# A change to a kernel

A Trainium2 kernel in Tile. Each change is traced through the code before it is run; then its result is given, and at the end why.

## The inputs

From the reference program:

~~~python
D_MODEL = 1024
BATCH = 1
SEQ = 512
DEPTH = 1
CHUNK = 64
Q_BLOCK = 128
D_FF = 2816
FFN_RES_WEIGHT = 0.5
ADA_SUBLAYERS = 3
ADA_WIDTH = ADA_SUBLAYERS * 3 * D_MODEL
MLA_HEADS = 8
MLA_Q_RANK = 256
MLA_KV_RANK = 128
MLA_NOPE = 64
MLA_ROPE = 32
MLA_V = 64
ROPE_THETA = 10000.0
CA_HEADS = 8
CA_HEAD_DIM = 64
CA_LEFT_CHUNKS = 8
CA_BAND = CA_LEFT_CHUNKS + 1
MAX_REL_DIST = 256
CA_WIDTH = CA_HEADS * CA_HEAD_DIM
MLA_OUT_WIDTH = MLA_HEADS * MLA_V
W_IN_COLS = MLA_Q_RANK + MLA_KV_RANK + MLA_ROPE + 3 * CA_WIDTH + 2 * D_MODEL
EPS = 1e-6
NEG_INF = -1e30
kernel_name = "hybrid_mla_chunkattn_macaron_adaln"
_drawn_inputs = setup_inputs
def setup_inputs(seed: int = 0) -> dict:
    key = jax.random.key(seed)
    ks = jax.random.split(key, 24)
    L, D = DEPTH, D_MODEL
    def w(k, shape, fan_in, mult=1.0):
        return jax.random.normal(k, shape, jnp.float32) * (mult * fan_in ** -0.5)
    def gain(k, shape):
        return 1.0 + 0.1 * jax.random.normal(k, shape, jnp.float32)
    offsets = jax.random.randint(ks[2], (BATCH, 1), 0, 64, dtype=jnp.int32) * CHUNK
    positions = offsets + jnp.arange(SEQ, dtype=jnp.int32)[None, :]
    return {
        "x": jax.random.normal(ks[0], (BATCH, SEQ, D), jnp.float32),
        "c": jax.random.normal(ks[1], (BATCH, D), jnp.float32),
        "positions": positions,
        "w_ada": w(ks[3], (L, D, ADA_WIDTH), D),
        "b_ada": 0.1 * jax.random.normal(ks[4], (L, ADA_WIDTH), jnp.float32),
        "ffn1_norm": gain(ks[5], (L, D)),
        "ffn1_w_in": w(ks[6], (L, D, 2 * D_FF), D),
        "ffn1_w_out": w(ks[7], (L, D_FF, D), D_FF),
        "mix_norm": gain(ks[8], (L, D)),
        "w_in": w(ks[9], (L, D, W_IN_COLS), D),
        "mla_q_norm": gain(ks[10], (L, MLA_Q_RANK)),
        "mla_w_uq": w(ks[11], (L, MLA_Q_RANK, MLA_HEADS * (MLA_NOPE + MLA_ROPE)), MLA_Q_RANK),
        "mla_kv_norm": gain(ks[12], (L, MLA_KV_RANK)),
        "mla_w_ukv": w(ks[13], (L, MLA_KV_RANK, MLA_HEADS * (MLA_NOPE + MLA_V)), MLA_KV_RANK),
        "rel_bias": 0.5 * jax.random.normal(ks[14], (L, 2 * MAX_REL_DIST + 1, CA_HEADS), jnp.float32),
        "w_branch_a": w(ks[15], (L, MLA_OUT_WIDTH, D), MLA_OUT_WIDTH),
        "w_branch_b": w(ks[16], (L, CA_WIDTH, D), CA_WIDTH),
        "w_out": w(ks[17], (L, D, D), D),
        "ffn2_norm": gain(ks[18], (L, D)),
        "ffn2_w_in": w(ks[19], (L, D, 2 * D_FF), D),
        "ffn2_w_out": w(ks[20], (L, D_FF, D), D_FF),
        "final_norm": gain(ks[21], (D,)),
    }
def setup_inputs(seed=0):
    import zlib
    import numpy as np
    out = dict(_drawn_inputs(seed))
    spreads = {}
    factors = {'mix_norm': 2.803, 'mla_q_norm': 8.0, 'mla_kv_norm': 3.27}
    for name, (base, spread) in spreads.items():
        noise = np.random.default_rng([zlib.crc32(name.encode()), seed]).standard_normal(out[name].shape)
        drawn = base * np.exp(spread * noise) if base else spread * noise
        out[name] = __import__('jax').numpy.asarray(drawn.astype(out[name].dtype))
    for name, factor in factors.items():
        out[name] = (out[name] * factor).astype(out[name].dtype)
    return out
~~~

## The kernel

This version passes the check below.

~~~python
import math
from contextlib import ExitStack
import numpy as np
import concourse.bass as bass
import concourse.tile as tile
from concourse import mybir
from concourse.masks import make_identity
F32 = mybir.dt.float32
F32R = mybir.dt.float32r
I32 = mybir.dt.int32
AF = mybir.ActivationFunctionType
ALU = mybir.AluOpType
AX = mybir.AxisListType
PSUM = bass.MemoryType.PSUM
P = 128
S = 512
D = 1024
NT = S // P
KT = D // P
FF = 2816
NF = FF // P
F0 = 3
HEADS = 8
NOPE, ROPE = 64, 32
QD = NOPE + ROPE
HROPE = ROPE // 2
LAT = 256 + 128 + 32
EPS = 1e-6
BIG = 1e30
MLA_SCALE = QD ** -0.5
CA_SCALE = 64 ** -0.5
COL_FFN1, COL_MIX, COL_FFN2, COL_Q, COL_KV, COL_C = 0, 8, 16, 24, 26, 27
COL_B = 35
EARLY = 2
NCOL = COL_B + 72
def split_bits(value, bits, parts):
    out = []
    for _ in range(parts - 1):
        _, e = math.frexp(value)
        q = 2.0 ** (e - bits)
        piece = math.floor(value / q) * q
        out.append(piece)
        value -= piece
    out.append(float(np.float32(value)))
    return out
class Head:
    def __init__(self, blk, h, scores, mask, v, out):
        self.blk, self.nc, self.h, self.scores_into, self.mask, self.out = blk, blk.nc, h, scores, mask, out
        self.probs = blk.sc4((P, 10 * P))
        self.st = blk.stat()
        self.v = v
        self.offs = [P * (qi * (qi + 1) // 2) for qi in range(NT)]
        self.pts = {}
    def scores(self, qi):
        nc = self.nc
        n, o = (qi + 1) * P, self.offs[qi]
        s = self.blk.bank("s")
        self.scores_into(s, qi, n)
        p = self.probs[:, o:o + n]
        low, tot, inv = (self.st[:, 4 * qi + i:4 * qi + i + 1] for i in range(3))
        nc.vector.tensor_tensor_reduce(
            p, s[:, :n], self.mask[:, (NT - 1 - qi) * P:], 1.0, 3.0e38, ALU.add, ALU.min, low)
        nc.scalar.activation(p, p, AF.Exp, scale=-1.0, bias=low, accum_out=tot)
        nc.vector.reciprocal(inv, tot)
        nc.vector.tensor_scalar(p, p, inv, None, op0=ALU.mult)
    def turn(self, kb):
        nc = self.nc
        n = (NT - kb) * P
        pt = self.blk.bank("t")
        for i, qi in enumerate(range(kb, NT)):
            o = self.offs[qi] + kb * P
            nc.tensor.transpose(pt[:, i * P:(i + 1) * P], self.probs[:, o:o + P], self.blk.ident)
        pair = self.blk.slot([P, 2, 512], F32R, "pt")
        ph, pl = pair[:, 0], pair[:, 1]
        nc.scalar.copy(ph[:, :n], pt[:, :n])
        nc.vector.tensor_tensor(pl[:, :n], pt[:, :n], ph[:, :n].bitcast(F32), op=ALU.subtract)
        self.pts[kb] = ph, pl
    def values(self, kb):
        mm = self.nc.tensor.matmul
        if kb == 0:
            self.vs = self.blk.v_parts(self.v, self.h)
            self.o = self.blk.bank("o")
        n = (NT - kb) * P
        for i, part in enumerate(self.pts[kb]):
            mm(self.o[:, kb * P:], self.vs[:, kb], part[:, :n], start=kb == 0 and i == 0, stop=kb == NT - 1 and i == 1)
    def finish(self):
        nc, blk, h = self.nc, self.blk, self.h
        o32, b = blk.o32[:, h // 2 % 2], (h % 2) * 64
        main, rest = slice(b, b + 64), slice(64 - b, 128 - b)
        nc.scalar.copy(o32[main], self.o[rest])
        nc.vector.tensor_tensor(o32[main], self.o[main], o32[main], op=ALU.add)
        if h % 2:
            self.out.append(blk.slot([P, 2, S], F32R, "o_hl"))
            blk.split(o32, self.out[-1][:, 0], self.out[-1][:, 1])
class Fill:
    def __init__(self, ahead):
        self.jobs, self.ready, self.run, self.ahead = [], [], None, ahead
    def add(self, prepare, run):
        self.jobs.append((prepare, run))
    def look(self, n):
        while self.jobs and len(self.ready) < n:
            prepare, run = self.jobs.pop(0)
            self.ready.append((run, prepare()))
    def __call__(self, n):
        while n > 0:
            if self.run is None:
                self.look(1)
                if not self.ready:
                    return
                run, units = self.ready.pop(0)
                self.run = run(units)
                self.look(self.ahead)
            try:
                next(self.run)
                n -= 1
            except StopIteration:
                self.run = None
    def drain(self):
        self(1 << 30)
class Block:
    def __init__(self, tc, io, ctx):
        self.tc, self.nc, self.io = tc, tc.nc, io
        nc = self.nc
        self.fix = ctx.enter_context(tc.tile_pool(name="fix", bufs=1))
        self.ring = ctx.enter_context(tc.tile_pool(name="ring", bufs=3))
        self.main = ctx.enter_context(tc.tile_pool(name="main", bufs=NF))
        self.ps = ctx.enter_context(tc.tile_pool(name="ps", bufs=2, space=PSUM))
        fix = self.fix
        self.x = fix.tile([P, NT, D], F32, tag="x16", name="x_sb")
        dram = ctx.enter_context(tc.tile_pool(name="dram", bufs=1, space=bass.MemoryType.DRAM))
        self.x_home = [dram.tile([P, D], F32, name=f"x_home{t}") for t in range(NT)]
        self.hH = fix.tile([P, KT, S], F32R, name="h_hi")
        self.hL = fix.tile([P, KT, S], F32R, name="h_lo")
        self.ident = fix.tile([P, P], F32, name="ident")
        self.ones = fix.tile([P, P], F32R, name="ones")
        self.cols = fix.tile([P, NCOL], F32, name="cols_sb")
        self.cact = fix.tile([P, KT], F32, name="cact")
        self.neghalf = fix.tile([P, 4], F32, name="neghalf")
        self.scale = [fix.tile([P, KT], F32, name=f"scale{i}") for i in range(3)]
        self.shift = [fix.tile([P, KT], F32, name=f"shift{i}") for i in range(3)]
        self.cos = fix.tile([P, NT, HROPE], F32, name="cos_sb")
        self.sin = fix.tile([P, NT, HROPE], F32, name="sin_sb")
        self.ss = fix.tile([P, NT, 2], F32, name="ss")
        self.rstd = fix.tile([P, NT], F32, name="rstd")
        make_identity(nc, self.ident)
        nc.gpsimd.memset(self.ones.bitcast(F32), 1.0)
        nc.gpsimd.memset(self.neghalf, -0.5)
    def bank(self, tag):
        return self.ps.tile([P, 512], F32, tag=tag, name="ps_" + tag, bufs={"mm": 3, "o": 1}.get(tag, 2))
    def slot(self, shape, dtype, name):
        return self.main.tile(list(shape), dtype, tag="slot", name=name, bufs=NF)
    def sc4(self, shape=(P, D), dtype=F32):
        return self.ring.tile(list(shape), dtype, tag="sc4", name="sc4")
    def raw(self, n, src):
        t = self.ring.tile([P, n], F32, tag="raw", name="raw", bufs=4)
        self.nc.sync.dma_start(t, src)
        return t
    def split(self, src, hi, lo, low_engine=None):
        nc = self.nc
        nc.scalar.copy(hi, src)
        (low_engine or nc.vector).tensor_tensor(lo, src, hi.bitcast(F32), op=ALU.subtract)
    def unit(self, n, src, low_engine=None, store=None):
        raw = self.raw(n, src)
        if store:
            hi, lo = (store([P, n], F32R, "w" + p) for p in "hl")
        else:
            hi = self.ring.tile([P, n], F32R, tag="wh", name="wh")
            lo = self.ring.tile([P, n], F32R, tag="wl", name="wl")
        self.split(raw, hi, lo, low_engine or self.low_engine)
        return hi, lo
    def mm3(self, ps, lhs, rhs, start, stop):
        (lh, ll), (rh, rl) = lhs, rhs
        mm = self.nc.tensor.matmul
        mm(ps, lh, rh, start=start, stop=False)
        mm(ps, lh, rl, start=False, stop=False)
        mm(ps, ll, rh, start=False, stop=stop)
    def rsqrt(self, out, mean):
        nc = self.nc
        n = mean.shape[-1]
        nc.gpsimd.tensor_tensor(out, mean, self.neghalf[:, :n], op=ALU.pow)
    def square_half(self, t, hf, junk):
        self.nc.scalar.activation(
            junk, self.x[:, t, hf * 512:(hf + 1) * 512], AF.Square,
            scale=1.0 / 32.0, accum_out=self.ss[:, t, hf:hf + 1])
    def token_rstd(self, t):
        nc = self.nc
        nc.vector.tensor_scalar(self.ss[:, t, 0:1], self.ss[:, t, 0:1], EPS, None, op0=ALU.add)
        nc.vector.tensor_tensor(self.ss[:, t, 0:1], self.ss[:, t, 0:1], self.ss[:, t, 1:2], op=ALU.add)
        self.rsqrt(self.rstd[:, t:t + 1], self.ss[:, t, 0:1])
    def norm_token(self, t, which, xn):
        nc = self.nc
        nc.vector.tensor_scalar(xn, self.x[:, t], self.rstd[:, t:t + 1], None, op0=ALU.mult)
        h32 = xn.rearrange("p (k c) -> p k c", k=KT)
        for g in range(2):
            pt = self.bank("t")
            for j in range(4):
                nc.tensor.transpose(pt[:, j * P:(j + 1) * P], xn[:, (4 * g + j) * P:(4 * g + j + 1) * P], self.ident)
            for j in range(4):
                k = 4 * g + j
                sc, sh = self.scale[which][:, k:k + 1], self.shift[which][:, k:k + 1]
                if j == 0:
                    nc.vector.tensor_scalar(h32[:, k], pt[:, j * P:(j + 1) * P], sc, sh, op0=ALU.mult, op1=ALU.add)
                else:
                    nc.scalar.activation(h32[:, k], pt[:, j * P:(j + 1) * P], AF.Identity, scale=sc, bias=sh)
        ts = slice(t * P, (t + 1) * P)
        self.split(h32, self.hH[:, :, ts], self.hL[:, :, ts])
    def ada_step(self, acc, j, w, first=False):
        if first:
            self.nc.vector.tensor_scalar(acc, w, self.cact[:, j:j + 1], None, op0=ALU.mult)
        else:
            self.nc.vector.scalar_tensor_tensor(acc, w, self.cact[:, j:j + 1], acc, op0=ALU.mult, op1=ALU.add)
    def ada_columns(self, acc, vec):
        nc = self.nc
        res = self.ring.tile([P, KT], F32, tag="adac", name="adac", bufs=2)
        for g in range(0, KT, 4):
            pt = self.bank("t")
            for j in range(4):
                nc.tensor.transpose(pt[:, j * P:(j + 1) * P], acc[:, (g + j) * P:(g + j + 1) * P], self.ident)
            nc.vector.tensor_reduce(res[:, g:g + 4], pt.rearrange("p (j c) -> p j c", j=4), axis=AX.X, op=ALU.add)
        b = COL_B + KT * vec
        nc.vector.tensor_tensor(res, res, self.cols[:, b:b + KT], op=ALU.add)
        return res
    def ada_rows(self, acc, out):
        nc = self.nc
        hi, lo = self.sc4(dtype=F32R), self.sc4(dtype=F32R)
        self.split(acc, hi, lo)
        for hf in range(2):
            cs = slice(hf * 512, (hf + 1) * 512)
            ps = self.bank("t")
            nc.tensor.matmul(ps, self.ones, hi[:, cs], start=True, stop=False)
            nc.tensor.matmul(ps, self.ones, lo[:, cs], start=False, stop=True)
            nc.scalar.mul(out[:, cs], ps, 0.5)
    def ada_vector(self, vec):
        io, nc = self.io, self.nc
        layer, kind = divmod(vec, 3)
        acc = self.main.tile([P, D], F32, tag="ada", name="ada_acc", bufs=1)
        if kind == 2:
            nc.gpsimd.memset(acc, 0.0)
            nc.scalar.dma_start(acc[0:1], io["b_ada"][:, vec * D:(vec + 1) * D])
        for j in range(KT):
            self.ada_step(acc, j, self.raw(D, io["w_ada"][j * P:(j + 1) * P, vec * D:(vec + 1) * D]), j == 0 and kind < 2)
            yield
        if kind == 2:
            self.gate[layer] = self.fix.tile([P, D], F32, tag="gate", name="gate_bc", bufs=2)
            self.ada_rows(acc, self.gate[layer])
        else:
            res = self.ada_columns(acc, vec)
            if kind == 0:
                nc.vector.tensor_copy(self.shift[layer], res)
            else:
                col = (COL_FFN1, COL_MIX, COL_FFN2)[layer]
                nc.vector.scalar_tensor_tensor(
                    self.scale[layer], res, 1.0, self.cols[:, col:col + KT], op0=ALU.add, op1=ALU.mult)
        yield
    def vectors(self, vecs):
        for vec in vecs:
            yield from self.ada_vector(vec)
    @staticmethod
    def advance(gen, n):
        for _ in range(n):
            next(gen, None)
    def rope_angles(self):
        nc, io = self.nc, self.io
        n = NT * HROPE
        work = self.sc4((P, 4, n))
        pos_i = self.ring.tile([P, NT], I32, tag="posi", name="pos_i", bufs=1)
        freq, pos = work[:, 3, :HROPE], work[:, 3, HROPE:HROPE + NT]
        nc.scalar.dma_start(pos_i, io["pos"])
        nc.scalar.dma_start(freq, io["freq"])
        nc.vector.tensor_copy(pos, pos_i)
        ang, q, r = (work[:, i] for i in range(3))
        for t in range(NT):
            nc.vector.tensor_scalar(ang[:, t * HROPE:(t + 1) * HROPE], freq, pos[:, t:t + 1], None, op0=ALU.mult)
        magic = 1.5 * 2.0 ** 23
        nc.vector.tensor_scalar(q, ang, 1.0 / (2.0 * math.pi), magic, op0=ALU.mult, op1=ALU.add)
        nc.vector.tensor_scalar(q, q, magic, None, op0=ALU.subtract)
        big = magic * 2.0 ** 11
        nc.vector.tensor_scalar(r, q, big, big, op0=ALU.add, op1=ALU.subtract)
        nc.vector.tensor_tensor(q, q, r, op=ALU.subtract)
        for piece in split_bits(2.0 * math.pi, 12, 4):
            for part in (r, q):
                nc.vector.scalar_tensor_tensor(ang, part, -piece, ang, op0=ALU.mult, op1=ALU.add)
        lim = 3.1415925
        nc.vector.tensor_scalar(ang, ang, lim, -lim, op0=ALU.min, op1=ALU.max)
        sin = self.sin.rearrange("p t f -> p (t f)")
        cos = self.cos.rearrange("p t f -> p (t f)")
        nc.scalar.activation(sin, ang, AF.Sin)
        nc.scalar.activation(q, ang, AF.Sin, scale=0.5)
        nc.vector.tensor_tensor(q, q, q, op=ALU.mult)
        nc.vector.tensor_scalar(cos, q, -2.0, 1.0, op0=ALU.mult, op1=ALU.add)
    def start(self):
        nc, io = self.nc, self.io
        nc.scalar.dma_start(self.cols, io["cols"])
        for t in range(NT):
            nc.sync.dma_start(self.x[:, t], io["x"][t * P:(t + 1) * P])
        nc.scalar.activation(self.cact, self.cols[:, COL_C:COL_C + KT], AF.Silu)
        gain, bsc = self.cols[:, COL_FFN1:COL_FFN1 + KT], self.cols[:, COL_B + KT:COL_B + 2 * KT]
        base = self.ring.tile([P, KT], F32, tag="adac", name="base", bufs=2)
        nc.vector.scalar_tensor_tensor(base, bsc, 1.0, gain, op0=ALU.add, op1=ALU.mult)
        xns = []
        for t in range(NT):
            xn = self.slot([P, D], F32, "xn0")
            nc.scalar.activation(xn, self.x[:, t], AF.Square, scale=1.0 / 32.0, accum_out=self.ss[:, t, 0:1])
            nc.vector.tensor_scalar(self.ss[:, t, 1:2], self.ss[:, t, 0:1], EPS, None, op0=ALU.add)
            self.rsqrt(self.rstd[:, t:t + 1], self.ss[:, t, 1:2])
            nc.vector.tensor_scalar(xn, self.x[:, t], self.rstd[:, t:t + 1], None, op0=ALU.mult)
            xns.append(xn)
        with self.tc.manual_schedule(engines={mybir.EngineType.PE, mybir.EngineType.SP, mybir.EngineType.DVE}):
            return self.first_units(xns, gain, base)
    def first_units(self, xns, gain, base):
        nc, io = self.nc, self.io
        ones = self.ones.bitcast(F32)[:, 0:1]
        banks = [self.bank(tag) for tag in ("mm", "mm", "mm", "o", "s", "s")]
        turned = [self.slot([P, 2, S], F32, "xn_t") for _ in range(KT // 2)]
        def turn(k):
            pt = self.bank("t")
            for t in range(NT):
                nc.tensor.transpose(pt[:, t * P:(t + 1) * P], xns[t][:, k * P:(k + 1) * P], self.ident)
            nc.scalar.copy(turned[k // 2][:, k % 2], pt)
        accs, units = {}, {}
        def load(k):
            parts = []
            for g in range(2):
                parts.append(self.slot([P, D], F32, "w_first"))
                nc.sync.dma_start(parts[-1], io["w_first"][k, g])
            units[k] = self.unit(2 * F0 * P, io["w1_first"][k], low_engine=nc.gpsimd)
            accs[k] = self.slot([P, 2 * P], F32, "ada0"), parts
        def steps(k, js):
            if k < KT:
                acc, parts = accs[k]
                for j in js:
                    self.ada_step(acc, j, parts[j // 4][:, j % 4 * 2 * P:(j % 4 + 1) * 2 * P], j == 0)
        def modulate(k, between):
            acc, _ = accs.pop(k)
            pa = self.bank("t")
            for i in range(2):
                nc.tensor.matmul(pa[:, i:i + 1], acc[:, i * P:(i + 1) * P], ones, start=True, stop=True)
            sh, sc = self.shift[0][:, k:k + 1], self.scale[0][:, k:k + 1]
            nc.vector.tensor_scalar(sh, pa[:, 0:1], self.cols[:, COL_B + k:COL_B + k + 1], None, op0=ALU.add)
            nc.vector.tensor_scalar(sc, pa[:, 1:2], gain[:, k:k + 1], base[:, k:k + 1], op0=ALU.mult, op1=ALU.add)
            h32 = self.sc4((P, S))
            nc.scalar.activation(h32, turned[k // 2][:, k % 2], AF.Identity, scale=sc, bias=sh)
            between()
            self.split(h32, self.hH[:, k], self.hL[:, k])
        def mms(k, unit, group):
            hi, lo = unit
            for i in group:
                cs = slice(i * P, (i + 1) * P)
                self.mm3(banks[i], (hi[:, cs], lo[:, cs]), (self.hH[:, k], self.hL[:, k]), k == 0, k == KT - 1)
        turn(0)
        load(0)
        load(1)
        load(2)
        steps(0, range(KT))
        modulate(0, lambda: steps(1, range(4)))
        for k in range(1, KT):
            turn(k)
        for j in range(4):
            steps(1, (j + 4,))
            steps(2, (j,))
        for k in range(KT):
            if k + 3 < KT:
                load(k + 3)
            pairs = [((k + 2, j + 4), (k + 3, j)) for j in range(4)]
            def ahead(js):
                for j in js:
                    for kk, jj in pairs[j]:
                        steps(kk, (jj,))
            mms(k, units[k], range(EARLY))
            if k < KT - 1:
                modulate(k + 1, lambda: ahead(range(2)))
                ahead(range(2, 4))
            mms(k, units[k], range(EARLY, 2 * F0))
        return banks
    def swiglu(self, psg, psu):
        nc = self.nc
        sc = self.sc4((P, 2, S))
        nc.scalar.activation(sc[:, 0], psg, AF.Silu)
        nc.vector.tensor_tensor(sc[:, 1], sc[:, 0], psu, op=ALU.mult)
        act = self.slot([P, 2, S], F32R, "act")
        self.split(sc[:, 1], act[:, 0], act[:, 1])
        return act
    def ffn_up(self, w1, fs, side, early=0):
        jobs = [(f, gu) for f in fs for gu in range(2)]
        ps, units, acts = {}, {}, []
        def mms(job, ns):
            hi, lo = units[job]
            for k in range(KT):
                cs = slice(k * P, (k + 1) * P)
                self.mm3(ps[job][:, ns], (hi[:, cs], lo[:, cs]), (self.hH[:, k, ns], self.hL[:, k, ns]),
                         k == 0, k == KT - 1)
        for i, job in enumerate(jobs):
            f, gu = job
            units[job] = self.unit(D, w1[f, gu])
            ps[job] = self.bank("o" if f % 2 and gu else "mm")
            if i < early:
                mms(job, slice(0, S // 2))
                if i < early - 1:
                    continue
                for late in jobs[:early]:
                    mms(late, slice(S // 2, S))
            else:
                mms(job, slice(0, S))
            while len(acts) < len(fs) and (fs[len(acts)], 1) in ps:
                n = fs[len(acts)]
                acts.append(self.swiglu(ps[n, 0], ps[n, 1]))
                side(n)
        return acts
    def down(self, lhs, nk, w2, gate, tail, after, store=None):
        nc = self.nc
        nu = nk // 2
        def mms(u, unit, t, ps):
            hi, lo = unit
            for j in range(2):
                k = 2 * u + j
                cs = slice(j * 512, (j + 1) * 512)
                self.mm3(ps[t], lhs(k, t), (hi[:, cs], lo[:, cs]), k == 0, k == nk - 1)
        for hf in range(2):
            cs = slice(hf * 512, (hf + 1) * 512)
            ps = [self.bank(tag) for tag in (("mm", "mm", "mm", "o") if hf else ("s", "s", "t", "t"))]
            held = []
            for u in range(nu):
                unit = self.unit(D, w2[hf][:, 2 * u:2 * u + 2], store=store if hf else None)
                if u < nu - (tail if hf else 1):
                    for t in range(NT):
                        mms(u, unit, t, ps)
                else:
                    held.append((u, unit))
            for t in range(NT):
                for u, unit in held:
                    mms(u, unit, t, ps)
                y32 = self.sc4()
                y = y32[:, cs]
                nc.vector.tensor_tensor(y, ps[t], gate[:, cs], op=ALU.mult)
                nc.vector.tensor_tensor(self.x[:, t, cs], self.x[:, t, cs], y, op=ALU.add)
                self.square_half(t, hf, y)
                if hf:
                    self.token_rstd(t)
                    after(t, y32)
    def v_parts(self, v, h):
        nc = self.nc
        vs = self.vs[:, h % 2]
        o = (h % 2) * 64
        for i in range(2):
            src, dst = v[i][:, :, h * 64:(h + 1) * 64], vs[:, 2 * i:2 * i + 2]
            hi, lo = dst[:, :, o:o + 64], dst[:, :, 64 - o:128 - o]
            nc.scalar.copy(hi, src)
            nc.gpsimd.tensor_tensor(lo, src, hi.bitcast(F32), op=ALU.subtract)
        return vs
    def projection(self, src, evacuate):
        def run(unit):
            hi, lo = unit
            ps = self.bank("mm")
            for k in range(KT):
                cs = slice(k * P, (k + 1) * P)
                self.mm3(ps, (hi[:, cs], lo[:, cs]), (self.hH[:, k], self.hL[:, k]), k == 0, k == KT - 1)
                if k == KT - 1:
                    evacuate(ps)
                yield
        self.fill.add(lambda: self.unit(D, src), run)
    def branch(self, o, src, evacuate):
        def run(unit, m0):
            hi, lo = unit
            for m in (m0, m0 + 1):
                ps = self.bank("mm")
                for k in range(4):
                    cs = slice((m - m0) * 512 + k * P, (m - m0) * 512 + (k + 1) * P)
                    self.mm3(ps, (hi[:, cs], lo[:, cs]), (o[k][:, 0], o[k][:, 1]), k == 0, k == 3)
                    if k == 3:
                        evacuate(m, ps)
                    yield
        return [(lambda m0=m0: self.unit(D, src[:, m0:m0 + 2]), lambda unit, m0=m0: run(unit, m0)) for m0 in range(0, KT, 2)]
    def stat(self):
        return self.main.tile([P, 16], F32, tag="stat", name="stat", bufs=4)
    def latents(self, t, wlat, lat_q, lat_kv, kpe):
        nc = self.nc
        ts = slice(t * P, (t + 1) * P)
        ps = self.bank("s")
        for k in range(KT):
            hi, lo = wlat[k // 2]
            cs = slice(k % 2 * LAT, (k % 2 + 1) * LAT)
            self.mm3(ps[:, :LAT], (self.hH[:, k, ts], self.hL[:, k, ts]), (hi[:, cs], lo[:, cs]), k == 0, k == KT - 1)
        st = self.stat()
        lat = self.sc4((P, 2, 384))
        nc.scalar.activation(lat[:, 0, :256], ps[:, :256], AF.Square, scale=1.0 / 16.0, accum_out=st[:, 0:1])
        nc.scalar.activation(lat[:, 0, 256:], ps[:, 256:384], AF.Square, accum_out=st[:, 1:2])
        nc.vector.tensor_scalar(st[:, 1:2], st[:, 1:2], 1.0 / 128.0, None, op0=ALU.mult)
        nc.vector.tensor_scalar(st[:, 0:2], st[:, 0:2], EPS, None, op0=ALU.add)
        self.rsqrt(st[:, 2:4], st[:, 0:2])
        nc.vector.tensor_scalar(lat[:, 0, :256], ps[:, :256], st[:, 2:3], None, op0=ALU.mult)
        nc.vector.tensor_scalar(lat[:, 0, 256:], ps[:, 256:384], st[:, 3:4], None, op0=ALU.mult)
        nc.scalar.copy(kpe[:, t], ps[:, 384:LAT])
        yield
        pt = self.bank("mm")
        for j in range(3):
            js = slice(j * P, (j + 1) * P)
            nc.tensor.transpose(pt[:, js], lat[:, 0, js], self.ident)
        for j in range(3):
            js = slice(j * P, (j + 1) * P)
            nc.scalar.mul(lat[:, 1, js], pt[:, js], self.cols[:, COL_Q + j:COL_Q + j + 1])
        both = lat[:, 1, :256].rearrange("p (j c) -> p j c", j=2)
        self.split(both, lat_q[0][:, :, ts], lat_q[1][:, :, ts])
        self.split(lat[:, 1, 256:], lat_kv[:, 0, ts], lat_kv[:, 1, ts])
    def rotate(self, v, cos, sin, shape):
        x1, x2 = v
        a, b, c, d = (self.rot[:, i, :math.prod(shape)] for i in range(4))
        if len(shape) > 1:
            a, b, c, d = (z.rearrange("p (h f) -> p h f", h=shape[0]) for z in (a, b, c, d))
        tt = self.nc.vector.tensor_tensor
        tt(a, x1, cos, op=ALU.mult)
        tt(b, x2, sin, op=ALU.mult)
        tt(c, x1, sin, op=ALU.mult)
        tt(d, x2, cos, op=ALU.mult)
        tt(x1, a, b, op=ALU.subtract)
        tt(x2, c, d, op=ALU.add)
    def mla_inputs(self, kpe):
        nc, io, fill = self.nc, self.io, self.fill
        wlat = []
        for u in range(4):
            raw = self.raw(2 * LAT, io["w_lat"][:, 2 * u:2 * u + 2])
            wlat.append([self.slot([P, 2 * LAT], F32R, "wlat") for _ in range(2)])
            self.split(raw, *wlat[-1])
        lat_q = [self.slot([P, 2, S], F32R, "lat_q") for _ in range(2)]
        lat_kv = self.slot([P, 2, S], F32R, "lat_kv")
        self.rot = self.main.tile([P, 4, HEADS * HROPE], F32, tag="ada", name="rot", bufs=1)
        groups = ((0, 512), (512, 256))
        wq_tiles = [self.slot([P, 2, 512], F32R, "wq") for _ in range(3)]
        wq = [[(wq_tiles[k], slice(0, 512)), (wq_tiles[2], slice(k * 256, (k + 1) * 256))] for k in range(2)]
        wkv = [self.slot([P, 2, 512], F32R, "wkv") for _ in range(2)]
        for k in range(2):
            raw = self.raw(768, io["w_uq"][:, k])
            for (tile_, cs), (o, n) in zip(wq[k], groups):
                self.split(raw[:, o:o + n], tile_[:, 0, cs], tile_[:, 1, cs])
        raw = self.raw(D, io["w_ukv"])
        for g in range(2):
            self.split(raw[:, g * 512:(g + 1) * 512], wkv[g][:, 0], wkv[g][:, 1])
        q_tok, k_tok, v_a = [], [], []
        def queries(t):
            ts = slice(t * P, (t + 1) * P)
            q_tok.append(self.slot([P, HEADS * QD], F32, "q_tok"))
            q = q_tok[t]
            for g, (o, n) in enumerate(groups):
                ps = self.bank("mm")
                for k in range(2):
                    tile_, cs = wq[k][g]
                    self.mm3(ps[:, :n], (lat_q[0][:, k, ts], lat_q[1][:, k, ts]), (tile_[:, 0, cs], tile_[:, 1, cs]),
                             k == 0, k == 1)
                nc.scalar.mul(q[:, o:o + n], ps[:, :n], -MLA_SCALE)
            v = q.rearrange("p (h d) -> p h d", h=HEADS)
            cos = self.cos[:, t].unsqueeze(1).to_broadcast([P, HEADS, HROPE])
            sin = self.sin[:, t].unsqueeze(1).to_broadcast([P, HEADS, HROPE])
            self.rotate((v[:, :, NOPE:NOPE + HROPE], v[:, :, NOPE + HROPE:]), cos, sin, [HEADS, HROPE])
        def keys_values(t):
            ts = slice(t * P, (t + 1) * P)
            for g, (dst, name) in enumerate(((k_tok, "k_tok"), (v_a, "v_a"))):
                if t % 2 == 0:
                    dst.append(self.slot([P, 2, 512], F32, name))
                ps = self.bank("mm")
                self.mm3(ps, (lat_kv[:, 0, ts], lat_kv[:, 1, ts]), (wkv[g][:, 0], wkv[g][:, 1]), True, True)
                nc.scalar.copy(dst[t // 2][:, t % 2], ps)
        parts = []
        for t in range(NT):
            nc.scalar.dma_start(self.x_home[t], self.x[:, t])
            parts.append(self.latents(t, wlat, lat_q, lat_kv, kpe))
        first = lambda t: next(parts[t])
        def second(t):
            next(parts[t], None)
            self.rotate((kpe[:, t, :HROPE], kpe[:, t, HROPE:]), self.cos[:, t], self.sin[:, t], [HROPE])
        first(0)
        first(1)
        second(0)
        first(2)
        second(1)
        queries(0)
        keys_values(0)
        first(3)
        second(2)
        queries(1)
        keys_values(1)
        fill(2)
        second(3)
        queries(2)
        keys_values(2)
        fill(2)
        queries(3)
        keys_values(3)
        fill(3)
        return q_tok, k_tok, v_a
    def ca_pair(self, pr):
        nc, io = self.nc, self.io
        pair = []
        def evacuate(kind, ps):
            if not kind:
                pair.append([self.slot([P, 2, S], F32R, "ca_q")])
            else:
                pair[0] += [self.slot([P, 2, S], F32R, "ca_k") for _ in range(2)]
            for i in range(2):
                m, o = slice(i * 64, i * 64 + 64), slice(64 - i * 64, 128 - i * 64)
                if kind == 0:
                    q = pair[0][0][:, i]
                    nc.scalar.mul(q[m], ps[m], -CA_SCALE)
                    nc.vector.scalar_tensor_tensor(
                        q[o], ps[m], -CA_SCALE, q[m].bitcast(F32), op0=ALU.mult, op1=ALU.subtract)
                else:
                    kh, kl = pair[0][1 + i][:, 0], pair[0][1 + i][:, 1]
                    nc.scalar.copy(kh[m], ps[m])
                    nc.scalar.copy(kh[o], ps[m])
                    nc.vector.tensor_tensor(kl[m], ps[m], kh[m].bitcast(F32), op=ALU.subtract)
                    nc.vector.tensor_tensor(kl[o], ps[m], kh[m].bitcast(F32), op=ALU.subtract)
        for kind in range(2):
            self.projection(io["w_ca"][kind, pr], lambda ps, kind=kind: evacuate(kind, ps))
        return pair
    def ca_values(self, v_b):
        nc, io = self.nc, self.io
        def run(units, c):
            for t in range(NT):
                ts = slice(t * P, (t + 1) * P)
                ps = self.bank("mm")
                for k in range(KT):
                    hi, lo = units[k // 4]
                    cs = slice(k % 4 * 256, (k % 4 + 1) * 256)
                    self.mm3(ps[:, :256], (self.hH[:, k, ts], self.hL[:, k, ts]), (hi[:, cs], lo[:, cs]), k == 0, k == KT - 1)
                    if k == KT - 1:
                        nc.scalar.copy(v_b[t // 2][:, t % 2, c * 256:(c + 1) * 256], ps[:, :256])
                    yield
        for c in range(2):
            self.fill.add(lambda c=c: [self.unit(D, io["w_cav"][c][:, 4 * u:4 * u + 4]) for u in range(2)],
                          lambda units, c=c: run(units, c))
    def cycle(self, cur, nxt, steps):
        fill = self.fill
        if nxt:
            nxt = nxt()
        fill(steps[0])
        cur.turn(0)
        fill(steps[1])
        cur.turn(1)
        if nxt:
            nxt.scores(0)
            nxt.scores(1)
        fill(steps[2])
        cur.values(0)
        if nxt:
            nxt.scores(2)
        fill(steps[3])
        cur.turn(2)
        cur.values(1)
        fill(steps[4])
        if nxt:
            nxt.scores(3)
        cur.turn(3)
        fill(steps[5])
        cur.values(2)
        fill(steps[6])
        cur.values(3)
        cur.finish()
        return nxt
    def mix(self, after):
        nc = self.nc
        self.fill = Fill(2)
        with self.tc.manual_schedule(engines={mybir.EngineType.PE}):
            merged = self.attention()
        self.low_engine = nc.vector
        self.x = self.fix.tile([P, NT, D], F32, tag="x16", name="x_back")
        for t in range(NT):
            nc.scalar.dma_start(self.x[:, t], self.x_home[t])
        def lhs(k, t):
            ts = slice(t * P, (t + 1) * P)
            return merged[k][:, 0, ts], merged[k][:, 1, ts]
        self.down(lhs, KT, self.io["w_out"], self.gate[1], KT // 2, after, store=self.slot)
    def attention(self):
        nc, io, fill = self.nc, self.io, self.fill
        gate = []
        def gate_a(m, ps):
            if not gate:
                gate.append(self.fix.tile([P, KT, S], F32, tag="x16", name="gate_a"))
            nc.scalar.activation(gate[0][:, m], ps, AF.Tanh, scale=0.5)
        pairs = [self.ca_pair(0)]
        for m in range(KT):
            self.projection(io["w_gate"][0, m], lambda ps, m=m: gate_a(m, ps))
        kpe = self.main.tile([P, NT, ROPE], F32, tag="kpe", name="kpe", bufs=1)
        q_tok, k_tok, v_a = self.mla_inputs(kpe)
        self.low_engine = nc.gpsimd
        masks = self.slot([P, 2, 512], F32, "masks")
        self.vs = self.slot([P, 2, NT, P], F32R, "vs")
        self.o32 = self.slot([P, 2, 512], F32, "o32")
        zmask = masks[:, 0]
        nc.gpsimd.memset(zmask, 0.0)
        nc.gpsimd.memset(zmask[:64, 448:], BIG)
        kT = self.slot([P, 2, S], F32R, "kT")
        qT = self.slot([P, 2, S], F32R, "qT")
        pk = self.bank("t")
        for t in range(NT):
            nc.tensor.transpose(pk[:ROPE, t * P:(t + 1) * P], kpe[:, t], self.ident)
        nc.scalar.copy(kT[NOPE:QD, 0], pk[:ROPE])
        nc.vector.tensor_tensor(kT[NOPE:QD, 1], pk[:ROPE], kT[NOPE:QD, 0].bitcast(F32), op=ALU.subtract)
        o_a, o_b = [], []
        kh, kl = kT[:, 0], kT[:, 1]
        qh, ql = qT[:QD, 0], qT[:QD, 1]
        def mla_head(h):
            pq, pk = self.bank("t"), self.bank("t")
            for t in range(NT):
                ts = slice(t * P, (t + 1) * P)
                nc.tensor.transpose(pq[:QD, ts], q_tok[t][:, h * QD:(h + 1) * QD], self.ident)
            for t in range(NT):
                ts = slice(t * P, (t + 1) * P)
                nc.tensor.transpose(pk[:NOPE, ts], k_tok[t // 2][:, t % 2, h * NOPE:(h + 1) * NOPE], self.ident)
            nc.scalar.copy(qh, pq[:QD])
            nc.vector.tensor_tensor(ql, pq[:QD], qh.bitcast(F32), op=ALU.subtract)
            nc.scalar.copy(kh[:NOPE], pk[:NOPE])
            nc.vector.tensor_tensor(kl[:NOPE], pk[:NOPE], kh[:NOPE].bitcast(F32), op=ALU.subtract)
            def scores(s, qi, n):
                qs = slice(qi * P, (qi + 1) * P)
                self.mm3(s[:, :n], (qh[:, qs], ql[:, qs]), (kh[:QD, :n], kl[:QD, :n]), True, True)
            return Head(self, h, scores, zmask, v_a, o_a)
        def ca_head(h):
            while not pairs[h // 2] or len(pairs[h // 2][0]) < 3:
                fill(1)
            q, *ks = pairs[h // 2][0]
            k = ks[h % 2]
            bias = masks[:, (h + 1) % 2]
            nc.scalar.dma_start(bias, io["rel"][h])
            nc.gpsimd.tensor_scalar(bias, bias, -1.0, 0.0, op0=ALU.mult, op1=ALU.add)
            nc.gpsimd.memset(bias[:64, 448:], BIG)
            def scores(s, qi, n):
                qs = slice(qi * P, (qi + 1) * P)
                nc.tensor.matmul(s[:, :n], q[:, h % 2, qs], k[:, 0, :n], start=True, stop=False)
                nc.tensor.matmul(s[:, :n], q[:, h % 2, qs], k[:, 1, :n], start=False, stop=True)
            return Head(self, h, scores, bias, v_b, o_b)
        cur = mla_head(0)
        fill(5)
        for qi in range(NT):
            cur.scores(qi)
            fill(1 if qi < NT - 1 else 3)
        for h in range(1, HEADS):
            cur = self.cycle(cur, lambda: mla_head(h), (2, 2, 1, 1, 2, 1, 1))
        v_b = [self.slot([P, 2, 512], F32, "v_b") for _ in range(2)]
        self.ca_values(v_b)
        pairs.append(self.ca_pair(1))
        def gated_a(m, ps):
            nc.vector.scalar_tensor_tensor(gate[0][:, m], gate[0][:, m], 1.0, ps, op0=ALU.add, op1=ALU.mult)
        ya = self.branch(o_a, io["w_br_a"], gated_a)
        fill.jobs += ya[:1]
        pairs += [self.ca_pair(2), self.ca_pair(3)]
        fill.jobs += ya[1:]
        cur = self.cycle(cur, lambda: ca_head(0), (3, 3, 4, 4, 6, 6, 6))
        fill(48)
        for h in range(1, HEADS):
            cur = self.cycle(cur, lambda: ca_head(h), (1, 1, 2, 2, 1, 2, 1))
        merged = {}
        tbs = {}
        def gate_b(m, ps):
            tbs[m] = self.sc4((P, 2, 512))
            nc.scalar.activation(tbs[m][:, 0], ps, AF.Tanh, scale=0.5)
        def merge(m, ps):
            tb = tbs.pop(m)
            nc.vector.scalar_tensor_tensor(tb[:, 1], tb[:, 0], 1.0, ps, op0=ALU.add, op1=ALU.mult)
            nc.gpsimd.tensor_tensor(tb[:, 0], tb[:, 1], gate[0][:, m], op=ALU.add)
            merged[m] = self.slot([P, 2, S], F32R, "merged")
            self.split(tb[:, 0], merged[m][:, 0], merged[m][:, 1])
        yb = self.branch(o_b, io["w_br_b"], merge)
        for m in range(KT):
            self.projection(io["w_gate"][1, m], lambda ps, m=m: gate_b(m, ps))
            if m % 2:
                fill.jobs.append(yb[m // 2])
        self.cycle(cur, None, (3, 2, 2, 2, 2, 2, 0))
        fill.drain()
        return merged
    def build(self):
        nc, io = self.nc, self.io
        self.gate = {}
        self.low_engine = nc.vector
        banks = self.start()
        acts = [self.swiglu(banks[2 * i], banks[2 * i + 1]) for i in range(F0)]
        self.rope_angles()
        gen = self.vectors((2, 4, 3, 5, 7, 6))
        acts += self.ffn_up(io["w1a"], range(F0, NF), lambda f: self.advance(gen, 3))
        self.advance(gen, 99)
        def lhs(k, t):
            ts = slice(t * P, (t + 1) * P)
            return acts[k][:, 0, ts], acts[k][:, 1, ts]
        self.down(lhs, NF, io["w2a"], self.gate[0], 3, lambda t, xn: self.norm_token(t, 1, xn))
        self.mix(lambda t, xn: self.norm_token(t, 2, xn))
        fin = self.fix.tile([P, D], F32, tag="gate", name="final_gain", bufs=2)
        nc.scalar.dma_start(fin, io["final"].to_broadcast([P, D]))
        def finish(t, o32):
            for hf in range(2):
                cs = slice(hf * 512, (hf + 1) * 512)
                nc.vector.scalar_tensor_tensor(
                    o32[:, cs], self.x[:, t, cs], self.rstd[:, t:t + 1], fin[:, cs], op0=ALU.mult, op1=ALU.mult)
                nc.sync.dma_start(io["out"][t * P:(t + 1) * P, cs], o32[:, cs])
        gen = self.vectors((8,))
        acts[:] = self.ffn_up(io["w1b"], range(NF), lambda f: self.advance(gen, f >= 4), early=3)
        self.advance(gen, 99)
        self.down(lhs, NF, io["w2b"], self.gate[2], 3, finish)
def emit(tc, io):
    with ExitStack() as ctx:
        Block(tc, io, ctx).build()
def pack(inputs):
    a = {k: np.asarray(v) for k, v in inputs.items()}
    c = np.ascontiguousarray
    out = {}
    out["x"] = c(a["x"][0])
    col = lambda v: v.reshape(-1, P).T
    out["cols"] = c(np.concatenate([
        col(a["ffn1_norm"][0]), col(a["mix_norm"][0]), col(a["ffn2_norm"][0]),
        col(a["mla_q_norm"][0]), col(a["mla_kv_norm"][0]), col(a["c"][0]), col(a["b_ada"][0])], axis=1))
    out["pos"] = c(a["positions"][0].reshape(NT, P).T)
    freq = [float.fromhex(s) for s in FREQ]
    out["freq"] = c(np.broadcast_to(np.array(freq, np.float32), (P, HROPE)))
    wa, ba = a["w_ada"][0], a["b_ada"]
    out["w_ada"], out["b_ada"] = c(wa), c(ba)
    out["w_first"] = c(wa[:, :2 * D].reshape(2, 4, P, 2, KT, P).transpose(4, 0, 2, 1, 3, 5).reshape(KT, 2, P, 4 * 2 * P))
    for tag, n in (("a", "ffn1"), ("b", "ffn2")):
        w1 = a[n + "_w_in"][0].reshape(KT, P, 2, NF, P)
        out["w1" + tag] = c(w1.transpose(3, 2, 1, 0, 4).reshape(NF, 2, P, D))
        if tag == "a":
            out["w1_first"] = c(w1[:, :, :, :F0].transpose(0, 1, 3, 2, 4).reshape(KT, P, 2 * F0 * P))
        w2 = a[n + "_w_out"][0].reshape(NF, P, 2, 512)
        out["w2" + tag] = c(w2.transpose(2, 1, 0, 3))
    w = a["w_in"][0]
    kmaj = lambda m: m.reshape(KT, P, -1).transpose(1, 0, 2)
    out["w_lat"] = c(kmaj(w[:, :LAT]))
    tiles = lambda m: m.reshape(KT, P, -1, P).transpose(2, 1, 0, 3).reshape(-1, P, D)
    out["w_ca"] = c(np.stack([tiles(w[:, LAT:LAT + 512]), tiles(w[:, LAT + 512:LAT + 1024])]))
    out["w_cav"] = c(kmaj(w[:, LAT + 1024:LAT + 1536]).reshape(P, KT, 2, 256).transpose(2, 0, 1, 3))
    g0 = LAT + 1536
    out["w_gate"] = c(np.stack([tiles(w[:, g0:g0 + D]), tiles(w[:, g0 + D:g0 + 2 * D])]))
    out["w_uq"] = c(a["mla_w_uq"][0].reshape(2, P, 768).transpose(1, 0, 2))
    kv = a["mla_w_ukv"][0].reshape(P, HEADS, 2, 64)
    out["w_ukv"] = c(kv.transpose(0, 2, 1, 3).reshape(P, D))
    r = a["rel_bias"][0][::-1]
    r = np.pad(r, ((511 - 256, 0), (0, 0)), mode="edge").T
    out["rel"] = c(np.stack([r[:, P - 1 - p:P - 1 - p + S] for p in range(P)], axis=1))
    for n in ("a", "b"):
        out["w_br_" + n] = c(a["w_branch_" + n][0].reshape(4, P, KT, P).transpose(1, 2, 0, 3).reshape(P, KT, 512))
    out["w_out"] = c(a["w_out"][0].reshape(KT, P, 2, 512).transpose(2, 1, 0, 3))
    out["final"] = c(a["final_norm"][None])
    return out
FREQ = (
    "0x1.000000p+0", "0x1.1feb34p-1", "0x1.43d136p-2", "0x1.6c310ep-3", "0x1.99999ap-4", "0x1.ccab86p-5",
    "0x1.030dc4p-5", "0x1.235a72p-6", "0x1.47ae14p-7", "0x1.708938p-8", "0x1.9e7c6ep-9", "0x1.d22a50p-10",
    "0x1.0624dep-10", "0x1.26d42cp-11", "0x1.4b96bep-12", "0x1.74eea6p-13",
)
def kernel(**inputs):
    import concourse.bacc as bacc
    from concourse.bass_utils import run_bass_kernel_spmd
    nc = bacc.Bacc("TRN2", target_bir_lowering=False, num_devices=1)
    arrays = pack(inputs)
    io = {}
    for name, v in arrays.items():
        io[name] = nc.dram_tensor(name, v.shape, mybir.dt.from_np(v.dtype), kind="ExternalInput").ap()
    io["out"] = nc.dram_tensor("out", (S, D), F32, kind="ExternalOutput").ap()
    with tile.TileContext(nc) as tc:
        emit(tc, io)
    r = run_bass_kernel_spmd(nc, [arrays], core_ids=[0])
    return r.results[0]["out"].reshape(1, S, D)
~~~

## The check

Each version is built for the chip and then run in the instruction-level simulator with its race detector on. The run must end, and the outputs must be finite and agree with the reference within bounds. A version can fail by a data race, a semaphore race, a deadlock, NaN or inf, wrong values, a read of memory that it has not written, or a refusal by the build. The simulator fills memory that was never written with NaN and refuses most reads of bytes that still belong to an earlier tile. Tile gives a tile its slot at its first write; tiles of one tag take their slots in the order in which the code first writes them, while other ready work may be reordered; a deadlock over slots is found when the kernel is built. The race detector takes semaphore waits and drains, with what follows from them, as order. Queue order serves between TensorE's matmuls and transposes, except in the row-tile case below; on another engine it does not order a compute instruction's write after an earlier compute instruction's read, whatever the distance. It also counts as data races, when nothing orders them, two engines on one PSUM bank and 32-partition quadrant, reads included; two matmuls from different row tiles of one tiling mode into one bank and quadrant; and two Pool instructions in which different Q7 cores both read or both write the same 16 partitions, the cores being counted from each operand's start partition. A wait on an engine's compute instruction covers its earlier compute instructions. Most reads of SBUF or PSUM bytes last written under another tensor's name are refused, padding included.

## Change 1, to the kernel above

~~~diff
--- before.py
+++ after.py
@@ -31,7 +31,7 @@
 CA_SCALE = 64 ** -0.5
 COL_FFN1, COL_MIX, COL_FFN2, COL_Q, COL_KV, COL_C = 0, 8, 16, 24, 26, 27
 COL_B = 35
-EARLY = 2
+EARLY = 1
 NCOL = COL_B + 72
 def split_bits(value, bits, parts):
     out = []
@@ -291,76 +291,114 @@
     def start(self):
         nc, io = self.nc, self.io
         nc.scalar.dma_start(self.cols, io["cols"])
-        for t in range(NT):
-            nc.sync.dma_start(self.x[:, t], io["x"][t * P:(t + 1) * P])
-        nc.scalar.activation(self.cact, self.cols[:, COL_C:COL_C + KT], AF.Silu)
+        engines = {getattr(mybir.EngineType, e) for e in ("PE", "SP", "DVE", "Activation", "Pool")}
+        with self.tc.manual_schedule(engines=engines):
+            return self.first_units()
+    def first_units(self):
+        nc, io = self.nc, self.io
+        ones = self.ones.bitcast(F32)[:, 0:1]
         gain, bsc = self.cols[:, COL_FFN1:COL_FFN1 + KT], self.cols[:, COL_B + KT:COL_B + 2 * KT]
         base = self.ring.tile([P, KT], F32, tag="adac", name="base", bufs=2)
-        nc.vector.scalar_tensor_tensor(base, bsc, 1.0, gain, op0=ALU.add, op1=ALU.mult)
-        xns = []
-        for t in range(NT):
-            xn = self.slot([P, D], F32, "xn0")
-            nc.scalar.activation(xn, self.x[:, t], AF.Square, scale=1.0 / 32.0, accum_out=self.ss[:, t, 0:1])
-            nc.vector.tensor_scalar(self.ss[:, t, 1:2], self.ss[:, t, 0:1], EPS, None, op0=ALU.add)
-            self.rsqrt(self.rstd[:, t:t + 1], self.ss[:, t, 1:2])
-            nc.vector.tensor_scalar(xn, self.x[:, t], self.rstd[:, t:t + 1], None, op0=ALU.mult)
-            xns.append(xn)
-        with self.tc.manual_schedule(engines={mybir.EngineType.PE, mybir.EngineType.SP, mybir.EngineType.DVE}):
-            return self.first_units(xns, gain, base)
-    def first_units(self, xns, gain, base):
-        nc, io = self.nc, self.io
-        ones = self.ones.bitcast(F32)[:, 0:1]
         banks = [self.bank(tag) for tag in ("mm", "mm", "mm", "o", "s", "s")]
         turned = [self.slot([P, 2, S], F32, "xn_t") for _ in range(KT // 2)]
-        def turn(k):
-            pt = self.bank("t")
-            for t in range(NT):
-                nc.tensor.transpose(pt[:, t * P:(t + 1) * P], xns[t][:, k * P:(k + 1) * P], self.ident)
-            nc.scalar.copy(turned[k // 2][:, k % 2], pt)
-        accs, units = {}, {}
-        def load(k):
+        xns = [self.slot([P, D], F32, "xn0") for _ in range(NT)]
+        accs, raws, units, pts, pas = {}, {}, {}, {}, {}
+        def load_ada(k):
             parts = []
             for g in range(2):
                 parts.append(self.slot([P, D], F32, "w_first"))
                 nc.sync.dma_start(parts[-1], io["w_first"][k, g])
-            units[k] = self.unit(2 * F0 * P, io["w1_first"][k], low_engine=nc.gpsimd)
             accs[k] = self.slot([P, 2 * P], F32, "ada0"), parts
+        def load_w(k):
+            raws[k] = self.raw(2 * F0 * P, io["w1_first"][k])
+        def split_w(k):
+            hi = self.ring.tile([P, 2 * F0 * P], F32R, tag="wh", name="wh")
+            lo = self.ring.tile([P, 2 * F0 * P], F32R, tag="wl", name="wl")
+            self.split(raws.pop(k), hi, lo, nc.gpsimd)
+            units[k] = hi, lo
         def steps(k, js):
             if k < KT:
                 acc, parts = accs[k]
                 for j in js:
                     self.ada_step(acc, j, parts[j // 4][:, j % 4 * 2 * P:(j % 4 + 1) * 2 * P], j == 0)
-        def modulate(k, between):
+        def turn(k, ts=range(NT)):
+            if k not in pts:
+                pts[k] = self.bank("t")
+            for t in ts:
+                nc.tensor.transpose(pts[k][:, t * P:(t + 1) * P], xns[t][:, k * P:(k + 1) * P], self.ident)
+        def keep(k):
+            nc.scalar.copy(turned[k // 2][:, k % 2], pts.pop(k))
+        def gather(k):
             acc, _ = accs.pop(k)
-            pa = self.bank("t")
+            pas[k] = self.bank("t")
             for i in range(2):
-                nc.tensor.matmul(pa[:, i:i + 1], acc[:, i * P:(i + 1) * P], ones, start=True, stop=True)
+                nc.tensor.matmul(pas[k][:, i:i + 1], acc[:, i * P:(i + 1) * P], ones, start=True, stop=True)
+        def vectors(k):
+            pa = pas.pop(k)
             sh, sc = self.shift[0][:, k:k + 1], self.scale[0][:, k:k + 1]
             nc.vector.tensor_scalar(sh, pa[:, 0:1], self.cols[:, COL_B + k:COL_B + k + 1], None, op0=ALU.add)
             nc.vector.tensor_scalar(sc, pa[:, 1:2], gain[:, k:k + 1], base[:, k:k + 1], op0=ALU.mult, op1=ALU.add)
+            return sc, sh
+        def modulate(k, src, sc, sh, between=None):
             h32 = self.sc4((P, S))
-            nc.scalar.activation(h32, turned[k // 2][:, k % 2], AF.Identity, scale=sc, bias=sh)
-            between()
+            nc.scalar.activation(h32, src, AF.Identity, scale=sc, bias=sh)
+            if between:
+                between()
             self.split(h32, self.hH[:, k], self.hL[:, k])
         def mms(k, unit, group):
             hi, lo = unit
             for i in group:
                 cs = slice(i * P, (i + 1) * P)
                 self.mm3(banks[i], (hi[:, cs], lo[:, cs]), (self.hH[:, k], self.hL[:, k]), k == 0, k == KT - 1)
-        turn(0)
-        load(0)
-        load(1)
-        load(2)
+        def square(t):
+            nc.scalar.activation(xns[t], self.x[:, t], AF.Square, scale=1.0 / 32.0, accum_out=self.ss[:, t, 0:1])
+        def rstd(t):
+            nc.vector.tensor_scalar(self.ss[:, t, 1:2], self.ss[:, t, 0:1], EPS, None, op0=ALU.add)
+            self.rsqrt(self.rstd[:, t:t + 1], self.ss[:, t, 1:2])
+        def normed(t):
+            nc.vector.tensor_scalar(xns[t], self.x[:, t], self.rstd[:, t:t + 1], None, op0=ALU.mult)
+        load_ada(0)
+        for t in range(NT):
+            nc.sync.dma_start(self.x[:, t], io["x"][t * P:(t + 1) * P])
+        load_w(0)
+        for k in range(1, 4):
+            load_ada(k)
+            load_w(k)
+        nc.scalar.activation(self.cact, self.cols[:, COL_C:COL_C + KT], AF.Silu)
+        nc.vector.scalar_tensor_tensor(base, bsc, 1.0, gain, op0=ALU.add, op1=ALU.mult)
+        for t in range(NT):
+            square(t)
         steps(0, range(KT))
-        modulate(0, lambda: steps(1, range(4)))
-        for k in range(1, KT):
-            turn(k)
+        rstd(0)
+        rstd(1)
+        gather(0)
+        normed(0)
+        rstd(2)
+        sc, sh = vectors(0)
+        normed(1)
+        turn(0, (0, 1))
+        turn(1, (0, 1))
+        normed(2)
+        rstd(3)
+        normed(3)
+        turn(0, (2, 3))
+        modulate(0, pts.pop(0), sc, sh)
+        split_w(0)
+        turn(1, (2, 3))
+        keep(1)
+        steps(1, range(4))
         for j in range(4):
             steps(1, (j + 4,))
             steps(2, (j,))
+        turn(2)
+        keep(2)
+        split_w(1)
+        turn(3)
+        keep(3)
         for k in range(KT):
-            if k + 3 < KT:
-                load(k + 3)
+            if 4 <= k + 3 < KT:
+                load_ada(k + 3)
+                load_w(k + 3)
             pairs = [((k + 2, j + 4), (k + 3, j)) for j in range(4)]
             def ahead(js):
                 for j in js:
@@ -368,8 +406,15 @@
                         steps(kk, (jj,))
             mms(k, units[k], range(EARLY))
             if k < KT - 1:
-                modulate(k + 1, lambda: ahead(range(2)))
+                gather(k + 1)
+                sc, sh = vectors(k + 1)
+                modulate(k + 1, turned[(k + 1) // 2][:, (k + 1) % 2], sc, sh, lambda: ahead(range(2)))
                 ahead(range(2, 4))
+            if 4 <= k + 4 < KT:
+                turn(k + 4)
+                keep(k + 4)
+            if k + 2 < KT:
+                split_w(k + 2)
             mms(k, units[k], range(EARLY, 2 * F0))
         return banks
     def swiglu(self, psg, psu):
~~~

### Trace

1. The hunks, in order.
- `EARLY = 2` becomes 1: only the split of `mms` over the six accumulation banks moves.
- `start` now does only the `cols` DMA, then enters `manual_schedule` with PE, SP, DVE, Activation and Pool.
- `first_units` takes over `cact`, `base`, the x loads, the squares, rstd and `xns`. Tags touched: `slot` (22), `raw` (4), `wh`/`wl` (3), `sc4` (3), PSUM `t` (2), `adac` (2).
- `load` splits into `load_ada`, `load_w` and `split_w`. `turn` splits into `turn` and `keep`. `modulate` splits into `gather`, `vectors` and `modulate`.
- The prologue and the k loop are reordered. k=0 modulates directly from PSUM.

2. Names and operands. `modulate(0, pts.pop(0), sc, sh)` makes ScalarE read a PSUM bank with per-partition scale and bias from `self.scale[0]` and `self.shift[0]` in SBUF. The Trainium skill's PSUM page lets ScalarE read PSUM at element alignment. `norm_token` uses the same form. The Pool operands are `rsqrt` on `rstd`, `ss`, `neghalf` and the low halves of `split_w`, all in SBUF, so Pool never touches PSUM. `Activation` and `Pool` are the engine names by which the skill's DMA page calls those two queues; the enum itself is not printed.

3. PSUM tag `t`, two slots, in code order. Is a third ever needed too early?
- `gather(0)` writes pas0. `vectors(0)` reads it and is its last accessor.
- `turn(0, (0, 1))` takes the second slot. `turn(1, (0, 1))` is the third tile and needs pas0 released.
- DVE before that release: base, `steps(0)`, rstd adds 0 and 1, `normed(0)`, rstd add 2, `vectors(0)`. None needs a transpose. `vectors(0)` needs only `gather(0)`, which is first on PE.
- pts0 is freed by the activation of `modulate(0)`, which needs `turn(0, (2, 3))`. That needs `normed(2)` and `normed(3)`, with no dependence on pts1 beyond PE order.
- On PE, `turn(1, (0, 1))` sits before `turn(0, (2, 3))` and waits only for `vectors(0)` and `normed(1)`. No cycle.
- pts1 is freed by `keep(1)`. Then `turn(2)`/`keep(2)`, `turn(3)`/`keep(3)`, and in the loop `gather(k+1)`/`vectors(k+1)`, `turn(k+4)`/`keep(k+4)` each take one and return it. Every allocation finds a slot freed by earlier code.

4. Half-filled banks. pts0 gets columns 0:256, then pts1 gets 0:256, then pts0 gets 256:512. Does the second visit harm the first? A transpose that clears bits clears bits and not data by the skill's PSUM page, and no accumulation runs in these banks. `modulate(0)` and `keep(1)` read after all four transposes, so no ScalarE read meets a PE write. The six accumulators lie in other banks: 3 `mm`, 1 `o`, 2 `s`, plus 2 `t`, eight in all.

5. Tag `slot`, 22 slots, in first-write order. `load_ada(0..3)` takes 8 `w_first`; the squares take 4 `xn0` (12); ada0(0) makes 13; turned[0], by `keep(1)`, 14; ada0(1) and ada0(2) 16; turned[1] 17. At k=0 ada0(3) makes 18 and turned[2] 19. At k=1 `load_ada(4)` makes 21 and ada0(4) 22. All that holds even with nothing released.
At k=2 `load_ada(5)` needs two more. `w_first` of 0 and 1 were finished by `steps(0)` and `steps(1)`, and ada0(0) by `gather(0)`, so they are free. By k=4 the live tiles are 4 `xn0` at most, about 4 `w_first`, 2 or 3 accumulators and 3 turned tiles. Nothing waits on later code.

6. Tags `raw` and `wh`/`wl`. `load_w(0..3)` fills the 4 raws. `load_w(4)` at k=1 follows `split_w(0)`, `split_w(1)` and `split_w(2)` in code, so a slot is free. `split_w(2)` at k=0 takes the third `wh`. `split_w(3)` at k=1 needs unit 0 finished: `mms(0, units[0], range(EARLY, 2 * F0))` ends iteration 0, ahead of `gather(2)` on PE. ScalarE reaches `split_w(3)` only after `modulate(2)`, which also needs PE to have passed that point. It closes.

7. Are all indices produced before use?
- Steps: k=0 runs `steps(2, 4..7)` and `steps(3, 0..3)`; k=4 runs (6, 4..7) and (7, 0..3); k=5 runs (7, 4..7) and skips 8. `gather(k+1)` pops an accumulator with all eight steps done: 1 in the prologue, 2 at k=0, 7 at k=5 before the gather at k=6.
- Loads: `4 <= k + 3 < KT` gives 4..7 at k=1..4; 1 to 3 come from the prologue. `steps(4, ...)` at k=1 follows `load_ada(4)` of the same trip.
- Turns: 1 to 3 in the prologue, 4..7 at k=0..3. `modulate(4)` at k=3 reads what `keep(4)` wrote at k=0.
- Splits: 0 and 1 in the prologue, 2..7 at k=0..5. `raws[4]` is loaded at k=1 and split at k=2.

8. Unwritten memory: `turned[0][:, 0]` is no longer written, because `keep(0)` is gone. Is it read? `modulate(k + 1, turned[...])` starts at index 1, which is `turned[0][:, 1]`. The other halves, 2 to 7, are all kept. Nothing reads the gap.

9. Prologue data. `square(t)` writes junk to `xns[t]` and the sum to `ss[:, t, 0:1]`; `rstd(t)` adds EPS into `ss[:, t, 1:2]` and takes the power; `normed(t)` overwrites `xns[t]` from `self.x`. Each is a Tile dependency across engines, so semaphores follow. `rstd(3)` precedes `normed(3)`. `cact` is written before `steps(0)`, and `base` before `vectors(0)`. `cols` is loaded from the scalar queue before Silu. Identity, ones and neghalf come from `__init__`.

10. Fixed queue order as a deadlock source. ScalarE: Silu, four squares, `modulate(0)`, `split_w(0)`, `keep(1)`, `keep(2)`, `split_w(1)`, `keep(3)`. DVE: `modulate(0)`'s low half comes before `steps(1)`, and it waits on ScalarE's copy, which waits only on earlier DVE and PE work. Pool: four powers, then low halves of splits. Every wait points to earlier code, so per-engine program order gives no cycle. SP holds only loads, whose slots were checked in steps 5 and 6.

11. Races. `sc4` h32 tiles rotate over 3 slots under Tile's tracking. The Pool instructions all start at partition 0, so each Q7 core keeps to its own partitions. `gather` uses columns 0 and 1 of one bank with `start=True` twice and never accumulates, so the clear of the second harms nothing.

12. Values. For k=0, scale and shift are applied to the same transposed normalised x, read from PSUM instead of an SBUF copy. The k order in each bank still has `start` at k=0 and `stop` at k=7. `EARLY = 1` leaves `range(1, 6)`, so each of the six banks is visited once per k. Same arithmetic.

13. Weighing. No fault was found. The riskiest new access is the reuse of the `t` bank by `turn(1, (0, 1))` while pts0 is half full. It closes on `sc, sh = vectors(0)`, which releases pas0 without waiting on any transpose. What is left is how the builder treats five manual engines at once, which is not printed. The forecast is a pass.

Verdict before the run: it passes the check (chance of passing: 88 in 100).

### Result

The version passed the check.

## Why change 1 passed

A near version read memory that it had not written, or went out of bounds:

~~~text
RuntimeError: Attempt to read data for sbuf tensor ada0_137 (id: 43) accessed memory that's uninitialized
~~~

From that version to this one:

~~~diff
--- before.py
+++ after.py
@@ -387,6 +387,8 @@
         turn(1, (2, 3))
         keep(1)
-        for j in range(KT):
-            steps(1, (j,))
+        steps(1, range(4))
+        for j in range(4):
+            steps(1, (j + 4,))
+            steps(2, (j,))
         turn(2)
         keep(2)
~~~

The easiest place to break was the split of `ada_step` work between the prologue and the k loop. At k=0, `pairs` gives `((2, j + 4), (3, j))`, so the loop supplies accumulator 2 only with steps 4 to 7. `ada_step` writes without reading only when `j == 0`; every other step is a `scalar_tensor_tensor` that reads `acc`. Steps 0 to 3 of accumulator 2 must therefore come from the prologue line `steps(2, (j,))`, beside `steps(1, (j + 4,))`.

The near version ran `for j in range(KT): steps(1, (j,))` instead. Accumulator 1 was complete, but accumulator 2 never got step 0, and `steps(2, (4,))` at k=0 read an `acc` nobody had written. That fits the message, "sbuf tensor ada0_137 ... uninitialized"; `ada0` is the name of the `accs[k]` tiles. That `ada0_137` is `accs[2]` is likely, since the message gives no k. Accumulators 3 to 7 get steps 0 to 3 in the trip whose `k + 3` is their number and 4 to 7 in the next, so only 2 lacked a start.

The rule, that a tile must be written before it is read, comes from the check's text and the message; the step counts come from the code. The simulator pass settles nothing about the chip.

The trace in hindsight. Step 7 decided it, checking that each accumulator has "all eight steps done". For accumulator 2 it lists only `steps(2, 4..7)` at k=0 and leaves out the prologue's `steps(2, (j,))` for 0 to 3, the line that the near version lacked. Its conclusion holds.

One count is false: step 5 says that by k=4 there are "3 turned tiles" live. There `modulate(5)` reads `turned[2]`, and `turned[3]` holds 6 and 7; `turned[1]` was last read by `modulate(3)` at k=2. So two are live, and the slot finding stands.

Step 13 ranked the `t` bank reuse riskiest; the near version failed elsewhere. The pass settles its doubt about five manual engines, and step 2's about the enum names.

To carry over. When accumulation steps are moved between a prologue and a pipelined loop, list for each accumulator which line runs its first, writing step (`j == 0`), above all for those that the loop enters halfway.
